# A change to a kernel

A Trainium2 kernel in Tile. Each change is traced through the code before it is run; then its result is given, and at the end why.

## The inputs

From the reference program:

~~~python
D_MODEL = 1024
BATCH = 1
SEQ = 256
DEPTH = 2
GDN_HEADS = D_MODEL // 256
GDN_DK = 128
GDN_DV = 128
GDN_CONV = 4
GDN_CHUNK = 64
MOBA_HEADS = D_MODEL // 128
MOBA_DH = 64
MOBA_BLOCK = 256
MOBA_TOPK = 3
MOBA_QCHUNK = 32
ROPE_DIMS = MOBA_DH // 4
ROPE_THETA = 500000.0
GDN_QK_W = GDN_HEADS * GDN_DK
GDN_V_W = GDN_HEADS * GDN_DV
MOBA_W = MOBA_HEADS * MOBA_DH
D_MIX = GDN_V_W + MOBA_W
IN_SPLITS = (GDN_QK_W, GDN_QK_W, GDN_V_W, GDN_HEADS, GDN_HEADS, GDN_V_W, MOBA_W, MOBA_W, MOBA_W)
N_IN = sum(IN_SPLITS)
D_FF = 256 * ((8 * D_MODEL // 3 + 255) // 256)
FFN_CONV = 3
DEEPNORM_ALPHA = (2 * DEPTH) ** 0.25
DEEPNORM_BETA = (8 * DEPTH) ** -0.25
LN_EPS = 1e-5
NORM_EPS = 1e-6
GRID_W = 64
CTX_LEN = 256
N_MIXERS = 2
RET_HEADS = 4
RET_QK_DIM = D_MODEL // RET_HEADS
RET_V_DIM = 2 * D_MODEL // RET_HEADS
RET_CHUNK = 128
NAT_HEAD_DIM = 32
NAT_HEADS = D_MODEL // NAT_HEAD_DIM
NAT_WIN_ROWS = 8
NAT_WIN_COLS = 16
MLP_HIDDEN = 4 * D_MODEL
ROPE_BASE = 10000.0
def setup_inputs(seed=0):
    out = dict(first_inputs(seed))
    for name, value in second_inputs(seed + 1).items():
        if name != "x":
            out[name + "_2"] = value
    return out
def setup_inputs(seed=0):
    import zlib
    import numpy as np
    out = dict(_drawn_inputs(seed))
    spreads = {}
    factors = {'gdn_norm_g': 8.0, 'ffn_conv_b': 8.0, 'ada_b_2': 3.209, 'nat_rpb_2': 64.0}
    for name, (base, spread) in spreads.items():
        noise = np.random.default_rng([zlib.crc32(name.encode()), seed]).standard_normal(out[name].shape)
        drawn = base * np.exp(spread * noise) if base else spread * noise
        out[name] = jnp.asarray(drawn.astype(out[name].dtype))
    for name, factor in factors.items():
        out[name] = (out[name] * factor).astype(out[name].dtype)
    return out
~~~

## The kernel

This version passes the check below. Parts that the changes do not touch are left out, as marked.

~~~python
from contextlib import ExitStack
import numpy as np
import concourse.bass as bass
import concourse.tile as tile
from concourse import mybir
F32 = mybir.dt.float32
F32R = mybir.dt.float32r
AF = mybir.ActivationFunctionType
ALU = mybir.AluOpType
PSUM = bass.MemoryType.PSUM
P = 128
T = 256
D = 1024
KT = 8
FF = 2816
ALPHA = 4.0 ** 0.25
NEG = -1.0e30
def f32(t):
    return t.bitcast(F32)
class K:
    def __init__(self, ctx, tc, a):
        self.ctx, self.tc, self.nc, self.a = ctx, tc, tc.nc, a
        self.uid = 0
        self.cp = ctx.enter_context(tc.tile_pool(name="cp", bufs=1))
        self.wbufs = 5
        self.wp = ctx.enter_context(tc.tile_pool(name="wp", bufs=self.wbufs))
        self.xp = ctx.enter_context(tc.tile_pool(name="xp", bufs=1))
        self.lp = ctx.enter_context(tc.tile_pool(name="lp", bufs=1))
        self.pa = ctx.enter_context(tc.tile_pool(name="pa", bufs=3, space=PSUM))
        self.pb = ctx.enter_context(tc.tile_pool(name="pb", bufs=4, space=PSUM))
        self.pc = ctx.enter_context(tc.tile_pool(name="pc", bufs=1, space=PSUM))
        self.todo, self.units, self.every = [], 0, 4
        self.act_set, self.act_load, self.act_group = None, None, []
    def act(self, out, src, func, **kw):
        tc = self.tc
        name = "silu_and_others" if func == AF.Silu else "natural_log_exp_and_others"
        order = mybir.DependencyInfo(mybir.DependencyClass.NoSync, mybir.DependencyReason.DATA)
        if name != self.act_set:
            load = self.nc.scalar.preload_act_table_set(name).ins
            for i in self.act_group:
                tc.add_manual_dep(load, i.name, order, reason="table")
            self.act_set, self.act_load, self.act_group = name, load, []
        i = self.nc.scalar.activation(out, src, func, **kw).ins
        tc.add_manual_dep(i, self.act_load.name, order, reason="table")
        self.act_group.append(i)
    def pace(self):
        self.units += 1
        if self.todo and self.units % self.every == 0:
            self.todo.pop(0)()
    def nm(self, s):
        self.uid += 1
        return f"{s}_{self.uid}"
    def const(self, name, shape):
        t = self.cp.tile(list(shape), F32, name=self.nm(name), tag=name)
        self.nc.gpsimd.dma_start(t, self.a[name])
        return t
    def psa(self):
        return self.pa.tile([P, 512], F32, name=self.nm("psa"), tag="psa")
    def psb(self):
        return self.pb.tile([P, 512], F32, name=self.nm("psb"), tag="psb")
    def wunit(self, src, k, c):
        nc, wp = self.nc, self.wp
        n = k * c
        self.pace()
        raw = wp.tile([P, 1024], F32, name=self.nm("wr"), tag="wr", bufs=4)
        v = lambda t: t[:, :n].rearrange("p (k c) -> p k c", k=k)
        nc.sync.dma_start(v(raw), src)
        h = wp.tile([P, 1024], F32R, name=self.nm("wh"), tag="wh", bufs=self.wbufs)
        l = wp.tile([P, 1024], F32R, name=self.nm("wl"), tag="wl", bufs=self.wbufs)
        nc.scalar.activation(h[:, :n], raw[:, :n], AF.Copy)
        nc.vector.tensor_tensor(l[:, :n], raw[:, :n], f32(h[:, :n]), op=ALU.subtract)
        return v(h), v(l)
    def split(self, h, l, src):
        self.nc.scalar.activation(h, src, AF.Copy)
        self.nc.vector.tensor_tensor(l, src, f32(h), op=ALU.subtract)
    def mm_cm(self, tiles, xh, xl, ks, first=True, last=True):
        mm = self.nc.tensor.matmul
        nk = len(ks)
        for i in range(nk + 1):
            if i < nk:
                for wh, wl, ps, s, e in tiles:
                    mm(ps, wh(ks[i][0]), xh(ks[i][1]), start=first and s and i == 0, stop=False)
                    mm(ps, wl(ks[i][0]), xh(ks[i][1]), start=False, stop=False)
            if i > 0:
                for wh, wl, ps, s, e in tiles:
                    mm(ps, wh(ks[i - 1][0]), xl(ks[i - 1][1]), start=False, stop=last and e and i == nk)
    def gemm(self, groups, nk, xh, xl, w0=0, apart=False):
        for k0 in range(0, nk, 4):
            kk = min(4, nk - k0)
# ... lines 90 to 104 left out
    def banks(self, m, ntok):
        outs = []
        per = 512 // ntok
        for i in range(m):
            if i % per == 0:
                b = self.psa()
            outs.append((b[:, (i % per) * ntok:(i % per + 1) * ntok], i % per == 0, i % per == per - 1 or i == m - 1))
        return outs
    def proj_cm(self, w, col0, ntiles, xh, xl, consume, ntok=T, nk=KT, w0=0):
        for j in range(0, ntiles, 2):
            outs = self.banks(2, ntok)
            self.gemm([(w, col0 + j * P, outs)], nk, xh, xl, w0=w0, apart=j + 2 == ntiles)
            for i in range(2):
                consume(j + i, outs[i][0])
    def proj_tm(self, w, col0, xh, xl, consume, tts):
        mm = self.nc.tensor.matmul
        ps = [self.psa() if i < 2 else self.psb() for i in range(len(tts))]
        for u in range(4):
            src = w[2 * u * P:(2 * u + 2) * P, col0:col0 + 512].rearrange("(k p) c -> p k c", p=P)
            h, l = self.wunit(src, 2, 512)
            for i, t in enumerate(tts):
                ts = slice(t * P, (t + 1) * P)
                for k in range(2):
                    kk = 2 * u + k
                    mm(ps[i], xh[:, kk, ts], h[:, k], start=kk == 0, stop=False)
                    mm(ps[i], xh[:, kk, ts], l[:, k], start=False, stop=False)
                    mm(ps[i], xl[:, kk, ts], h[:, k], start=False, stop=kk == KT - 1)
        for i, t in enumerate(tts):
            consume(t, ps[i])
    def ln_begin(self, s):
        r1 = self.lp.tile([P, T], F32, name=self.nm("r1"), tag="r1" + s)
        r2 = self.lp.tile([P, T], F32, name=self.nm("r2"), tag="r2" + s)
        return r1, r2
    def ln_add(self, st, r, n):
        nc = self.nc
        r1, r2 = st
        if n == 0:
            nc.scalar.activation(r2, r, AF.Square)
            nc.gpsimd.tensor_scalar(r1, r, 1.0, None, op0=ALU.mult)
        else:
            sq = self.lp.tile([P, T], F32, name=self.nm("sq"), tag="sq", bufs=2)
            nc.scalar.activation(sq, r, AF.Square)
            nc.vector.tensor_tensor(r1, r1, r, op=ALU.add)
            nc.vector.tensor_tensor(r2, r2, sq, op=ALU.add)
    def ln_stats(self, st, scale_ones, eps):
        nc = self.nc
        r1, r2 = st
        ps = self.psb()
        nc.tensor.matmul(ps[:, :T], scale_ones, r1, start=True, stop=True)
        nc.tensor.matmul(ps[:, T:], scale_ones, r2, start=True, stop=True)
        mean = self.lp.tile([P, T], F32, name=self.nm("mean"), tag="mean")
        rstd = self.lp.tile([P, T], F32, name=self.nm("rstd"), tag="rstd")
        m2 = self.lp.tile([P, T], F32, name=self.nm("m2"), tag="sq", bufs=2)
        nc.scalar.activation(m2, ps[:, :T], AF.Square)
        nc.vector.tensor_tensor(rstd, ps[:, T:], m2, op=ALU.subtract)
        nc.scalar.activation(mean, ps[:, :T], AF.Copy)
        self.rsqrt(rstd, rstd, eps)
        return mean, rstd
    def rsqrt(self, out, src, eps):
        nc = self.nc
        self.act(out, src, AF.Ln, bias=eps)
        self.act(out, out, AF.Exp, scale=-0.5)
    def ln_apply(self, r, mean, rstd, g, n):
        nc = self.nc
        nc.vector.tensor_tensor(r, r, mean, op=ALU.subtract)
        nc.vector.scalar_tensor_tensor(r, r, g[:, n:n + 1], rstd, op0=ALU.mult, op1=ALU.mult)
    def consts1(self):
        self.ident = self.const("ident", (P, P))
        self.ut = self.const("ut", (P, P))
        self.ones = self.const("ones", (P, P))
        self.onesd = self.cp.tile([P, P], F32, name="onesd")
        self.onesv = self.cp.tile([P, P], F32, name="onesv")
        self.nc.vector.memset(self.onesd, 1.0 / D)
        self.nc.vector.memset(self.onesv, 1.0 / P)
        self.eps5 = self.cp.tile([P, 1], F32, name="eps5")
        self.eps6 = self.cp.tile([P, 1], F32, name="eps6")
        self.nc.vector.memset(self.eps5, 1e-5)
        self.nc.vector.memset(self.eps6, 1e-6)
    def ada_begin(self):
        nc, a = self.nc, self.a
        self.pk2 = self.const("pk2", (P, 72))
        self.adab = self.const("adab", (P, 96))
        cc = self.const("cc", (P, 2 * KT))
        self.sc32 = self.cp.tile([P, KT, 32], F32, name="sc32")
        nc.vector.memset(self.sc32, 0.0)
        self.act(self.sc32[:, :, 0:2], cc.rearrange("p (k m) -> p k m", m=2), AF.Silu)
        self.mod = self.cp.tile([P, 2, 2, 48], F32, name="mod")
        self.todo = [lambda i=i, g=g, k=k: self.ada_step(i, g, k) for i in range(2) for g in range(3) for k in range(KT)]
    def ada_step(self, i, g, k):
        nc = self.nc
        if k == 0:
            self.ada_ps = self.pc.tile([P, 512], F32, name=self.nm("adp"), tag="adp")
        for q in range(2):
            raw = self.wp.tile([P, 1024], F32, name=self.nm("wr"), tag="wr", bufs=4)
            c0 = g * 2048 + q * 1024
            nc.sync.dma_start(raw, self.a["ada_w"][i, k * P:(k + 1) * P, c0:c0 + 1024])
            for j in range(2):
                jj = 2 * q + j
                nc.tensor.matmul(self.ada_ps[32 * jj:32 * jj + 32], self.sc32[:, k], raw[:, 512 * j:512 * j + 512],
                                 start=k == 0, stop=k == KT - 1)
        if k == KT - 1:
            rows = self.wp.tile([P, 1024], F32, name=self.nm("adr"), tag="wr", bufs=4)[:, 0:512]
            nc.scalar.activation(rows, self.ada_ps, AF.Copy)
            pt = self.pc.tile([P, 512], F32, name=self.nm("adt"), tag="adp")
            for b in range(4):
                nc.tensor.transpose(pt[:, b * P:(b + 1) * P], rows[:, b * P:(b + 1) * P], self.ident)
            v = pt.rearrange("p (b j m) -> p b j m", b=4, j=4)
            for m in range(2):
                ab = self.adab[:, 48 * i + 16 * g:48 * i + 16 * g + 16].rearrange("p (j b) -> p b j", j=4)
                o = self.mod[:, i, m, 16 * g:16 * g + 16].rearrange("p (j b) -> p b j", j=4)
                nc.vector.tensor_tensor(o, v[:, :, :, m], ab, op=ALU.add)
            if g == 2:
                for q in (8, 32):
                    nc.vector.tensor_scalar(self.mod[:, i, :, q:q + 8], self.mod[:, i, :, q:q + 8], 1.0, None, op0=ALU.add)
    def mods(self, i, m):
        return [self.mod[:, i, m, 8 * q:8 * q + 8] for q in range(6)]
    def block1(self, stop):
        nc, tc, a = self.nc, self.tc, self.a
        self.x2 = self.xp.tile([P, KT, 2 * T], F32, name="x2")
        self.xh2 = self.xp.tile([P, KT, 2 * T], F32R, name="xh2")
        self.xl2 = self.xp.tile([P, KT, 2 * T], F32R, name="xl2")
        self.x, self.xh, self.xl = (t[:, :, T:] for t in (self.x2, self.xh2, self.xl2))
        for k in range(0, KT, 2):
            nc.sync.dma_start(self.x[:, k:k + 2], a["xT"][k * P:(k + 2) * P].rearrange("(k p) t -> p k t", p=P))
            self.split(self.xh[:, k:k + 2], self.xl[:, k:k + 2], self.x[:, k:k + 2])
        with ExitStack() as es:
            self.c1 = es.enter_context(tc.tile_pool(name="c1", bufs=1))
            c1 = {}
            for name, shape in (("mts", (P, 7, P)), ("dmask", (P, P)), ("cmask", (P, 256)),
                                ("ropec", (P, T)), ("ropes", (P, T)), ("roper", (P, P))):
                c1[name] = self.c1.tile(list(shape), F32, name=name)
                nc.gpsimd.dma_start(c1[name], a[name])
            self.k1 = c1
            for layer in range(2):
                self.hybrid(layer, stop == 1 and layer == 1)
    def hybrid(self, L, final):
        nc, tc, a = self.nc, self.tc, self.a
        pk = self.c1.tile([P, 265], F32, name=self.nm("pk"), tag="pk", bufs=2)
        nc.gpsimd.dma_start(pk, a["pk1"][L])
        cw = pk[:, 0:48].rearrange("p (n j) -> p n j", j=4)
        self.pk = dict(cw=cw, alog=pk[:, 48:52], dtb=pk[:, 52:56], ng=pk[:, 56:57],
                       g1=pk[:, 57:65], b1=pk[:, 65:73], g2=pk[:, 73:81], b2=pk[:, 81:89],
                       fw=pk[:, 89:221].rearrange("p (n j) -> p n j", j=3), fb=pk[:, 221:265])
        with tc.tile_pool(name=self.nm("mx"), bufs=1) as mp:
            self.mixer(L, mp)
        with tc.tile_pool(name=self.nm("ff"), bufs=1) as fp:
            self.ffn(L, fp, final)
    def mixer(self, L, mp):
        nc, a, pk, c1 = self.nc, self.a, self.pk, self.k1
        w = a["w_in"][L]
        xh, xl = self.xh, self.xl
        t_ = lambda shape, name, **kw: mp.tile(list(shape), F32, name=self.nm(name), tag=name, **kw)
        t2 = lambda name: mp.tile([P, 4, P], F32, name=self.nm(name), tag="t2", bufs=9)
        t1 = lambda name: mp.tile([P, T], F32, name=self.nm(name), tag="t1", bufs=6)
        V, S, G, PE = nc.vector, nc.scalar, nc.gpsimd, nc.tensor
        mixh, mixl = self.xh2[:, :, :T], self.xl2[:, :, :T]
        wab = t_((P, KT, 8), "wab")
        nc.sync.dma_start(wab, a["wab"][L])
        wabh = mp.tile([P, KT, 8], F32R, name=self.nm("wabh"), tag="wabh")
        wabl = mp.tile([P, KT, 8], F32R, name=self.nm("wabl"), tag="wabl")
        self.split(wabh, wabl, wab)
        pab = self.psb()
        X = (lambda k: xh[:, k, :], lambda k: xl[:, k, :])
        M = (lambda k: mixh[:, k, :], lambda k: mixl[:, k, :])
        self.mm_cm([(lambda k: wabh[:, k], lambda k: wabl[:, k], pab[:8, :T], True, True)],
                   *X, [(k, k) for k in range(KT)])
        lg = t_((8, T), "lg")
        S.activation(lg, pab[:8, :T], AF.Copy)
        qk = mp.tile([P, 4, 2, T], F32, name=self.nm("qk"), tag="b8")
        vT = mp.tile([P, 4, T], F32, name=self.nm("vT"), tag="a4")
        def conv(n, ps):
            cw = pk["cw"][:, n, :]
            y = t1("cy")
            S.activation(y, ps, AF.Copy, scale=cw[:, 3:4])
            for j in (2, 1, 0):
                s = 3 - j
                V.scalar_tensor_tensor(y[:, s:], ps[:, :T - s], cw[:, j:j + 1], y[:, s:], op0=ALU.mult, op1=ALU.add)
            dst = qk[:, n, 0] if n < 4 else qk[:, n - 4, 1] if n < 8 else vT[:, n - 8]
            self.act(dst, y, AF.Silu)
        self.proj_cm(w, 0, 12, *X, conv)
        zT = t_((P, 4, T), "zT")
        self.proj_cm(w, 1544, 4, *X, lambda n, ps: self.act(zT[:, n], ps, AF.Silu))
        pt = self.psb()
        for c in range(2):
            PE.transpose(pt[:, c * 8:c * 8 + 8], lg[:, c * P:(c + 1) * P], self.ident[:8, :8])
        ptv = pt[:, :16].rearrange("p (c m) -> p c m", m=8)
        sp = t_((P, 2, 4), "sp")
# ... lines 292 to 297 left out
        for c in range(2):
            V.tensor_tensor(sp[:, c], ptv[:, c, 0:4], pk["dtb"], op=ALU.add)
        self.act(beta, ptv[:, :, 4:8], AF.Exp, scale=-1.0)
        self.act(nea, pk["alog"], AF.Exp)
        V.scalar_tensor_tensor(e1, sp, -1.0, sp, op0=ALU.mult, op1=ALU.max)
        self.act(e1, e1, AF.Exp, scale=-1.0)
        V.tensor_scalar(u1, e1, 1.0, None, op0=ALU.add)
        self.act(l1, u1, AF.Ln)
        V.tensor_scalar(u1, u1, -1.0, 1e-30, op0=ALU.add, op1=ALU.add)
        V.reciprocal(u1, u1)
# ... lines 308 to 335 left out
        DT = [t2("DT") for c in range(2)]
        ATT = [t_((P, 4, P), f"ATT{c}") for c in range(2)]
        INV = [t_((P, 4, P), f"INV{c}") for c in range(2)]
        INT = [t_((P, 4, P), f"INT{c}") for c in range(2)]
        vb = [t_((P, 4, P), f"vb{c}") for c in range(2)]
        at = [t_((P, 4, P), f"at{c}") for c in range(2)]
        def amask(c, s):
            am = t2("am")
            (V if s < 2 else G).tensor_tensor(am, at[c], c1["mts"][:, s:s + 1, :].broadcast_to([P, 4, P]), op=ALU.mult)
            return am
# ... lines 346 to 411 left out
        S.activation(nw, v3(pw), AF.Copy, scale=-1.0)
# ... lines 413 to 417 left out
        st = t2("st")
# ... lines 419 to 444 left out
        qr = mp.tile([P, 4, T], F32, name=self.nm("qr"), tag="a4")
        kv = mp.tile([P, 8, T], F32, name=self.nm("kv"), tag="b8")
        kr = kv[:, 0:4]
        vm = kv[:, 4:8].rearrange("p (t a) c -> p t (a c)", t=2)
        def rope(dst):
            def f(n, ps):
                d = dst[:, n]
                S.activation(d, ps, AF.Copy)
                pr = self.psb()
                PE.matmul(pr[:, :T], c1["roper"], d, start=True, stop=True)
                tm = t1("rt")
                V.tensor_tensor(tm, pr[:, :T], c1["ropes"], op=ALU.mult)
                G.tensor_tensor(d, d, c1["ropec"], op=ALU.mult)
                V.tensor_tensor(d, d, tm, op=ALU.add)
            return f
# ... lines 460 to 483 left out
        def turn(h):
# ... lines 485 to 492 left out
            if i == 0:
                return
            po = self.psb()
            for i in range(2):
                hp = slice(64 * i, 64 * i + 64)
                vc = slice(j * P + 64 * i, j * P + 64 * i + 64)
                pT = live[2 * j + i]
                PE.matmul(po[hp, 0:P], vm[:, 0, vc], pT[:, 0:P], start=True, stop=True)
                PE.matmul(po[hp, P:T], vm[:, 0, vc], pT[:, P:2 * P], start=True, stop=False)
                PE.matmul(po[hp, P:T], vm[:, 1, vc], pT[:, 2 * P:3 * P], start=False, stop=True)
            self.split(mixh[:, 4 + j], mixl[:, 4 + j], po[:, :T])
        scores(0)
        for h in range(8):
            if h < 7:
                scores(h + 1)
            turn(h)
        st_ = self.ln_begin("")
        def resid(n, ps):
            V.scalar_tensor_tensor(self.x[:, n], self.x[:, n], ALPHA, ps, op0=ALU.mult, op1=ALU.add)
            self.ln_add(st_, self.x[:, n], n)
        self.proj_cm(a["w_out"][L], 0, KT, *M, resid)
        self.ln_finish(st_, self.x, pk["g1"], self.emit_plain(pk["b1"]))
    def ln_finish(self, st_, x, g, emit):
        mean, rstd = self.ln_stats(st_, self.onesd, self.eps5)
        for n in range(KT):
            self.ln_apply(x[:, n], mean, rstd, g, n)
            emit(n, x[:, n])
    def emit_plain(self, b):
        nc = self.nc
        def f(n, x):
            nc.scalar.activation(self.xh[:, n], x, AF.Identity, bias=b[:, n:n + 1])
            nc.vector.tensor_scalar(x, x, b[:, n:n + 1], None, op0=ALU.add)
            nc.vector.tensor_tensor(self.xl[:, n], x, f32(self.xh[:, n]), op=ALU.subtract)
        return f
    def emit_mod(self, b, sh, sc, xh, xl, keep=True):
        nc = self.nc
        if b is not None:
            bs = self.lp.tile([P, KT], F32, name=self.nm("bs"), tag="bs", bufs=4)
            ba = self.lp.tile([P, KT], F32, name=self.nm("ba"), tag="ba", bufs=4)
            nc.vector.tensor_tensor(bs, b, sc, op=ALU.mult)
            nc.vector.tensor_tensor(bs, bs, sh, op=ALU.add)
            nc.vector.tensor_scalar(ba, b, ALPHA, None, op0=ALU.mult)
        else:
            bs = sh
        def f(n, x):
            m = self.lp.tile([P, T], F32, name=self.nm("md"), tag="md", bufs=2)
            nc.vector.tensor_scalar(m, x, sc[:, n:n + 1], bs[:, n:n + 1], op0=ALU.mult, op1=ALU.add)
            self.split(xh[:, n], xl[:, n], m)
            if keep:
                if b is not None:
                    nc.gpsimd.tensor_scalar(x, x, ALPHA, ba[:, n:n + 1], op0=ALU.mult, op1=ALU.add)
                else:
                    nc.gpsimd.tensor_scalar(x, x, ALPHA, None, op0=ALU.mult)
        return f
    def emit_last(self, b):
        def f(n, x):
            self.nc.vector.tensor_scalar(x, x, b[:, n:n + 1], None, op0=ALU.add)
            self.nc.sync.dma_start(self.out[n * P:(n + 1) * P], x)
        return f
    def ffn(self, L, fp, final):
        nc, a, pk = self.nc, self.a, self.pk
        V, S = nc.vector, nc.scalar
        w = a["w_up"][L]
        hh = fp.tile([P, 22, T], F32R, name=self.nm("hh"), tag="hh")
        hl = fp.tile([P, 22, T], F32R, name=self.nm("hl"), tag="hl")
        t_ = lambda shape, name, **kw: fp.tile(list(shape), F32, name=self.nm(name), tag=name, **kw)
        X = (lambda k: self.xh[:, k], lambda k: self.xl[:, k])
        for j in range(0, 22, 2):
            o = [self.banks(2, T) for _ in range(2)]
            self.gemm([(w, half * FF + j * P, o[half]) for half in range(2)], KT, *X)
            for i in range(2):
                y = []
                for half in range(2):
                    n = half * 22 + j + i
                    ps = o[half][i][0]
                    yt = t_((P, T), f"fy{half}", bufs=2)
                    S.activation(yt, ps, AF.Identity, scale=pk["fw"][:, n, 2:3], bias=pk["fb"][:, n:n + 1])
                    for jj in (1, 0):
                        s = 2 - jj
                        V.scalar_tensor_tensor(yt[:, s:], ps[:, :T - s], pk["fw"][:, n, jj:jj + 1], yt[:, s:], op0=ALU.mult, op1=ALU.add)
                    y.append(yt)
                self.act(y[0], y[0], AF.Silu)
                V.tensor_tensor(y[0], y[0], y[1], op=ALU.mult)
                self.split(hh[:, j + i], hl[:, j + i], y[0])
        w = a["w_down"][L]
        st_ = self.ln_begin("")
        def resid(n, ps):
            V.scalar_tensor_tensor(self.x[:, n], self.x[:, n], ALPHA, ps, op0=ALU.mult, op1=ALU.add)
            self.ln_add(st_, self.x[:, n], n)
        self.proj_cm(w, 0, KT, lambda k: hh[:, k], lambda k: hl[:, k], resid, nk=22)
        self.ln_finish(st_, self.x, pk["g2"], self.emit_plain(pk["b2"]) if L == 0 else self.emit_last(pk["b2"]) if final
                       else self.emit_mod(pk["b2"], *self.mods(0, 0)[:2], self.xh, self.xl))
    def lnp(self, i, j):
        o = 32 * i + 16 * j
        return self.pk2[:, o:o + 8], self.pk2[:, o + 8:o + 16]
    def add_resid(self, streams, n, ps, last):
        for sl, g, st in streams:
            x = self.x2[:, n, sl]
            o = 0 if len(streams) == 1 else sl.start
            self.nc.vector.scalar_tensor_tensor(x, ps[:, o:o + T], g[:, n:n + 1], x, op0=ALU.mult, op1=ALU.add)
            if last:
                self.ln_add(st, x, n)
    def block2(self):
        nc, tc, a = self.nc, self.tc, self.a
        C, Lt = slice(0, T), slice(T, 2 * T)
        v2 = lambda sl: (self.xh2[:, :, sl], self.xl2[:, :, sl])
        nc.scalar.dma_start(self.x2[:, :, C], a["ctxT"].rearrange("(k p) t -> p k t", p=P))
        em = self.emit_mod(None, *self.mods(0, 1)[:2], *v2(C))
        for n in range(KT):
            em(n, self.x2[:, n, C])
        st = [(C, self.mods(0, 1)[2], self.ln_begin("c")), (Lt, self.mods(0, 0)[2], self.ln_begin(""))]
        with tc.tile_pool(name="rw", bufs=1) as rw:
            self.retention(rw, st)
        for m, (sl, _, s) in ((1, st[0]), (0, st[1])):
            g, b = self.lnp(0, 0)
            self.ln_finish(s, self.x2[:, :, sl], g, self.emit_mod(b, *self.mods(0, m)[3:5], *v2(sl)))
        st = [(C, self.mods(0, 1)[5], self.ln_begin("c")), (Lt, self.mods(0, 0)[5], self.ln_begin(""))]
        with tc.tile_pool(name="m0", bufs=1) as mp:
            self.mlp(mp, 0, st)
        for m, (sl, _, s) in ((1, st[0]), (0, st[1])):
            g, b = self.lnp(0, 1)
            self.ln_finish(s, self.x2[:, :, sl], g, self.emit_mod(b, *self.mods(1, m)[0:2], *v2(sl), keep=m == 0))
        st = [(Lt, self.mods(1, 0)[2], self.ln_begin(""))]
        with tc.tile_pool(name="nt", bufs=1) as np_:
            self.neighbours(np_, st)
        g, b = self.lnp(1, 0)
        self.ln_finish(st[0][2], self.x2[:, :, Lt], g, self.emit_mod(b, *self.mods(1, 0)[3:5], *v2(Lt)))
        st = [(Lt, self.mods(1, 0)[5], self.ln_begin(""))]
        with tc.tile_pool(name="m1", bufs=1) as mp:
            self.mlp(mp, 1, st)
        g, b = self.lnp(1, 1)
        self.ln_finish(st[0][2], self.x2[:, :, Lt], g, self.emit_last(b))
    def retention(self, rw, streams):
        nc, a = self.nc, self.a
        V, S, G, PE = nc.vector, nc.scalar, nc.gpsimd, nc.tensor
        w_ = lambda shape, name: rw.tile(list(shape), F32, name=self.nm(name), tag=name)
        X = (lambda k: self.xh2[:, k], lambda k: self.xl2[:, k])
        w = a["ret_w_in"]
        rope = w_((P, 4, T), "rope")
        nc.gpsimd.dma_start(rope, a["rope2"])
        onesv = w_((P, P), "ones512")
        V.memset(onesv, 1.0 / 512)
        wd = w_((P, 4, 2, 384), "wd")
        lg = w_((P, 8), "lg")
        with self.tc.tile_pool(name="rs", bufs=1) as sp:
            dm = sp.tile([P, 4, 640], F32, name="dm")
            nc.gpsimd.dma_start(dm, a["rdist"])
            self.act(lg, self.pk2[:, 64:72], AF.Exp)
            V.tensor_scalar(lg, lg, -1.0, None, op0=ALU.mult)
            for h in range(4):
                e = []
                for d in range(2):
                    t = sp.tile([P, 640], F32, name=self.nm("ed"), tag="ed", bufs=3)
                    V.scalar_tensor_tensor(t, dm[:, 2 * d], lg[:, 4 * d + h:4 * d + h + 1], dm[:, 2 * d + 1], op0=ALU.mult, op1=ALU.add)
                    self.act(t, t, AF.Exp)
                    e.append(t)
                V.tensor_tensor(wd[:, h, 0], e[0][:, 0:384], e[1][:, 256:640], op=ALU.add)
                V.tensor_tensor(wd[:, h, 1], e[0][:, 256:640], e[1][:, 0:384], op=ALU.add)
                V.tensor_scalar(wd[:, h], wd[:, h], 1.0 / 16, None, op0=ALU.mult)
        with self.tc.tile_pool(name="rt", bufs=1) as rp:
            self.ret_heads(rp, w, X, rope, onesv, wd, streams)
    def ret_heads(self, rp, w, X, rope, onesv, wd, streams):
        nc, a = self.nc, self.a
        V, S, G, PE = nc.vector, nc.scalar, nc.gpsimd, nc.tensor
        t_ = lambda shape, name, **kw: rp.tile(list(shape), F32, name=self.nm(name), tag=name, **kw)
        def roped(dst):
            def f(n, ps):
                d = dst[:, n]
                S.activation(d[:, :T], ps[:, :T], AF.Copy)
                tm = t_((P, T), "rtm", bufs=2)
                V.tensor_tensor(d[:, T:], ps[:, T:], rope[:, 2 * n], op=ALU.mult)
                V.tensor_tensor(tm[:64], ps[64:, T:], rope[64:, 2 * n + 1], op=ALU.mult)
                V.tensor_tensor(tm[64:], ps[:64, T:], rope[:64, 2 * n + 1], op=ALU.mult)
                V.tensor_tensor(d[:, T:], d[:, T:], tm, op=ALU.add)
            return f
        for h in range(4):
# ... lines 669 to 709 left out
            oh = rp.tile([P, 4, 512], F32R, name=self.nm("oh"), tag="oh")
            ol = rp.tile([P, 4, 512], F32R, name=self.nm("ol"), tag="ol")
            def gate(n, ps):
                sg = t_((P, 512), "sg", bufs=2)
                self.act(sg, ps, AF.Silu)
                V.tensor_tensor(o[:, n], o[:, n], mean, op=ALU.subtract)
                V.tensor_tensor(o[:, n], o[:, n], rstd, op=ALU.mult)
                V.tensor_tensor(o[:, n], o[:, n], sg, op=ALU.mult)
                self.split(oh[:, n], ol[:, n], o[:, n])
# ... lines 719 to 721 left out
    def mlp(self, mp, i, streams):
        nc, a = self.nc, self.a
        ntok = T * len(streams)
        off = 0 if len(streams) == 2 else T
        X = (lambda k: self.xh2[:, k, off:], lambda k: self.xl2[:, k, off:])
        for c in range(4):
            hh = mp.tile([P, 8, ntok], F32R, name=self.nm("hh"), tag="hh", bufs=2)
            hl = mp.tile([P, 8, ntok], F32R, name=self.nm("hl"), tag="hl", bufs=2)
            def act(n, ps):
                y = mp.tile([P, ntok], F32, name=self.nm("y"), tag="y", bufs=3)
                nc.scalar.activation(y, ps, AF.Relu)
                nc.scalar.activation(hh[:, n], y, AF.Square)
                nc.vector.tensor_tensor(y, y, y, op=ALU.mult)
                nc.vector.tensor_tensor(hl[:, n], y, f32(hh[:, n]), op=ALU.subtract)
            self.proj_cm(a["mlp_w1"][i], 1024 * c, 8, *X, act, ntok=ntok)
            self.proj_cm(a["mlp_w2"][i], 0, KT, lambda k: hh[:, k], lambda k: hl[:, k],
                         lambda n, ps: self.add_resid(streams, n, ps, c == 3), ntok=ntok, w0=8 * c)
    def neighbours(self, rp, streams):
        nc, a = self.nc, self.a
        V, S, G, PE = nc.vector, nc.scalar, nc.gpsimd, nc.tensor
        t_ = lambda shape, name, **kw: rp.tile(list(shape), F32, name=self.nm(name), tag=name, **kw)
        r_ = lambda shape, name, **kw: rp.tile(list(shape), F32R, name=self.nm(name), tag=name, **kw)
# ... lines 744 to 747 left out
        bias = [t_((P, 768), f"bias{i}") for i in range(nb)]
# ... lines 749 to 751 left out
            def put(t, ps, c=c):
                S.activation(v[:, t, 512 * c:512 * c + 512], ps, AF.Copy)
            self.proj_tm(w, 2048 + 512 * c, self.xh2, self.xl2, put, (0, 1, 2, 3))
        scale = 32.0 ** -0.5
# ... lines 756 to 758 left out
            def getq(n, ps):
                S.activation(qh[:, n], ps, AF.Copy, scale=scale)
                V.scalar_tensor_tensor(ql[:, n], ps, scale, f32(qh[:, n]), op0=ALU.mult, op1=ALU.subtract)
# ... lines 762 to 814 left out
def chan(v, n):
    return np.ascontiguousarray(np.asarray(v).reshape(n, P).T)
def constants():
# ... lines 818 to 847 left out
    r2 = np.zeros((P, 4, T), f)
    for n, pos in enumerate((t // 64, t % 64)):
        ang = (pos.astype(f)[None, :] * inv[:, None]).astype(f).astype(np.float64)
        r2[:, 2 * n] = np.tile(np.cos(ang), (2, 1))
# ... lines 852 to 861 left out
def layout(i):
# ... lines 863 to 868 left out
    pk = np.zeros((2, P, 265), np.float32)
    for L in range(2):
# ... lines 871 to 876 left out
        pk[L, :, 89:221] = g["ffn_conv_w"][L].reshape(3, 44, P).transpose(2, 1, 0).reshape(P, 132)
        pk[L, :, 221:265] = chan(g["ffn_conv_b"][L], 44)
    o["pk1"] = pk
    o["ctxT"] = np.ascontiguousarray(g["ctx_2"][0].T)
    o["cc"] = np.stack([chan(g["c_2"][0], KT), chan(g["c_ctx_2"], KT)], -1).reshape(P, 2 * KT)
    o["adab"] = np.concatenate([chan(g["ada_b_2"][i], 48) for i in range(2)], 1)
    pk2 = [chan(g[n][i, j], KT) for i in range(2) for j in range(2) for n in ("ln_g_2", "ln_b_2")]
# ... lines 884 to 886 left out
    o["nat_w_in"], o["nat_w_o"] = g["nat_w_in_2"][0], g["nat_w_o_2"][0]
    r2, c, m, kc = np.meshgrid(np.arange(2), np.arange(64), np.arange(6), np.arange(64), indexing="ij")
    start = np.clip(c - 8, 0, 48)
    inside = (kc >= start) & (kc < start + 16)
    b = g["nat_rpb_2"][0][:, m + 5 - r2, np.clip(kc - c + 15, 0, 30)]
    o["nbias"] = np.ascontiguousarray(np.where(inside[None], b, np.float32(NEG)).reshape(32, P, 384).astype(np.float32))
    return o
def tile_kernel(tc, a, out, stop=None):
    with ExitStack() as ctx:
        k = K(ctx, tc, a)
        k.out = out
        k.consts1()
        k.ada_begin()
        k.block1(stop)
        if stop != 1:
            k.block2()
def kernel(**inputs):
    import concourse.bacc as _bacc
    from concourse.bass_utils import run_bass_kernel_spmd as _run
    arrays = {f"in_{n}_dram": v for n, v in layout(inputs).items()}
    nc = _bacc.Bacc("TRN2", target_bir_lowering=False, num_devices=1)
    a = {n[3:-5]: nc.dram_tensor(n, v.shape, mybir.dt.from_np(v.dtype), kind="ExternalInput").ap()
         for n, v in arrays.items()}
    out = nc.dram_tensor("out_0_dram", (D, T), F32, kind="ExternalOutput").ap()
    with tile.TileContext(nc) as tc:
        tile_kernel(tc, a, out)
    r = _run(nc, [arrays], core_ids=[0])
    return np.ascontiguousarray(r.results[0]["out_0_dram"].T)[None]
~~~

## The check

Each version is built for the chip and then run in the instruction-level simulator with its race detector on. The run must end, and the outputs must be finite and agree with the reference within bounds. A version can fail by a data race, a semaphore race, a deadlock, NaN or inf, wrong values, a read of memory that it has not written, or a refusal by the build. The simulator fills memory that was never written with NaN and refuses most reads of bytes that still belong to an earlier tile. Tile gives a tile its slot at its first write; tiles of one tag take their slots in the order in which the code first writes them, while other ready work may be reordered; a deadlock over slots is found when the kernel is built.

## Change 1, to the kernel above

~~~diff
--- before.py
+++ after.py
@@ -30,6 +30,7 @@
         self.pb = ctx.enter_context(tc.tile_pool(name="pb", bufs=4, space=PSUM))
         self.pc = ctx.enter_context(tc.tile_pool(name="pc", bufs=1, space=PSUM))
         self.todo, self.units, self.every = [], 0, 4
+        self.pre = []
         self.act_set, self.act_load, self.act_group = None, None, []
     def act(self, out, src, func, **kw):
         tc = self.tc
@@ -45,14 +46,18 @@
         self.act_group.append(i)
     def pace(self):
         self.units += 1
+        if self.units > 2:
+            for _ in range(2):
+                if self.pre:
+                    self.pre.pop(0)()
         if self.todo and self.units % self.every == 0:
             self.todo.pop(0)()
     def nm(self, s):
         self.uid += 1
         return f"{s}_{self.uid}"
-    def const(self, name, shape):
-        t = self.cp.tile(list(shape), F32, name=self.nm(name), tag=name)
-        self.nc.gpsimd.dma_start(t, self.a[name])
+    def const(self, name, shape, pool=None):
+        t = (pool or self.cp).tile(list(shape), F32, name=self.nm(name), tag=name)
+        self.pre.append(lambda: self.nc.sync.dma_start(t, self.a[name]))
         return t
     def psa(self):
         return self.pa.tile([P, 512], F32, name=self.nm("psa"), tag="psa")
@@ -134,44 +139,44 @@
     def ln_begin(self, s):
         r1 = self.lp.tile([P, T], F32, name=self.nm("r1"), tag="r1" + s)
         r2 = self.lp.tile([P, T], F32, name=self.nm("r2"), tag="r2" + s)
-        return r1, r2
+        return [r1, r2, None, None]
     def ln_add(self, st, r, n):
         nc = self.nc
-        r1, r2 = st
+        r1, r2 = st[:2]
         if n == 0:
             nc.scalar.activation(r2, r, AF.Square)
-            nc.gpsimd.tensor_scalar(r1, r, 1.0, None, op0=ALU.mult)
+            st[2] = r
+            return
+        sq = self.lp.tile([P, T], F32, name=self.nm("sq"), tag="sq", bufs=3)
+        nc.scalar.activation(sq, r, AF.Square)
+        if n < KT - 1:
+            nc.vector.tensor_tensor(r1, st[2] if n == 1 else r1, r, op=ALU.add)
+            nc.vector.tensor_tensor(r2, r2, sq, op=ALU.add)
         else:
-            sq = self.lp.tile([P, T], F32, name=self.nm("sq"), tag="sq", bufs=2)
-            nc.scalar.activation(sq, r, AF.Square)
-            nc.vector.tensor_tensor(r1, r1, r, op=ALU.add)
-            nc.vector.tensor_tensor(r2, r2, sq, op=ALU.add)
+            st[2:] = r, sq
     def ln_stats(self, st, scale_ones, eps):
         nc = self.nc
-        r1, r2 = st
         ps = self.psb()
-        nc.tensor.matmul(ps[:, :T], scale_ones, r1, start=True, stop=True)
-        nc.tensor.matmul(ps[:, T:], scale_ones, r2, start=True, stop=True)
-        mean = self.lp.tile([P, T], F32, name=self.nm("mean"), tag="mean")
+        mean, msq = ps[:, :T], ps[:, T:]
+        nc.tensor.matmul(mean, scale_ones, st[0], start=True, stop=False)
+        nc.tensor.matmul(msq, scale_ones, st[1], start=False, stop=False)
+        nc.tensor.matmul(mean, scale_ones, st[2], start=False, stop=False)
+        nc.tensor.matmul(msq, scale_ones, st[3], start=False, stop=True)
         rstd = self.lp.tile([P, T], F32, name=self.nm("rstd"), tag="rstd")
-        m2 = self.lp.tile([P, T], F32, name=self.nm("m2"), tag="sq", bufs=2)
-        nc.scalar.activation(m2, ps[:, :T], AF.Square)
-        nc.vector.tensor_tensor(rstd, ps[:, T:], m2, op=ALU.subtract)
-        nc.scalar.activation(mean, ps[:, :T], AF.Copy)
+        m2 = self.lp.tile([P, T], F32, name=self.nm("m2"), tag="sq", bufs=3)
+        nc.scalar.activation(m2, mean, AF.Square)
+        nc.vector.tensor_tensor(rstd, msq, m2, op=ALU.subtract)
         self.rsqrt(rstd, rstd, eps)
         return mean, rstd
     def rsqrt(self, out, src, eps):
         nc = self.nc
         self.act(out, src, AF.Ln, bias=eps)
         self.act(out, out, AF.Exp, scale=-0.5)
-    def ln_apply(self, r, mean, rstd, g, n):
-        nc = self.nc
-        nc.vector.tensor_tensor(r, r, mean, op=ALU.subtract)
-        nc.vector.scalar_tensor_tensor(r, r, g[:, n:n + 1], rstd, op0=ALU.mult, op1=ALU.mult)
     def consts1(self):
         self.ident = self.const("ident", (P, P))
         self.ut = self.const("ut", (P, P))
-        self.ones = self.const("ones", (P, P))
+        self.ones = self.cp.tile([P, P], F32, name="ones")
+        self.nc.vector.memset(self.ones, 1.0)
         self.onesd = self.cp.tile([P, P], F32, name="onesd")
         self.onesv = self.cp.tile([P, P], F32, name="onesv")
         self.nc.vector.memset(self.onesd, 1.0 / D)
@@ -182,14 +187,15 @@
         self.nc.vector.memset(self.eps6, 1e-6)
     def ada_begin(self):
         nc, a = self.nc, self.a
+        cc = self.const("cc", (P, 2 * KT))
         self.pk2 = self.const("pk2", (P, 72))
         self.adab = self.const("adab", (P, 96))
-        cc = self.const("cc", (P, 2 * KT))
         self.sc32 = self.cp.tile([P, KT, 32], F32, name="sc32")
         nc.vector.memset(self.sc32, 0.0)
-        self.act(self.sc32[:, :, 0:2], cc.rearrange("p (k m) -> p k m", m=2), AF.Silu)
         self.mod = self.cp.tile([P, 2, 2, 48], F32, name="mod")
-        self.todo = [lambda i=i, g=g, k=k: self.ada_step(i, g, k) for i in range(2) for g in range(3) for k in range(KT)]
+        def begin():
+            self.act(self.sc32[:, :, 0:2], cc.rearrange("p (k m) -> p k m", m=2), AF.Silu)
+        self.todo = [begin] + [lambda i=i, g=g, k=k: self.ada_step(i, g, k) for i in range(2) for g in range(3) for k in range(KT)]
     def ada_step(self, i, g, k):
         nc = self.nc
         if k == 0:
@@ -232,15 +238,15 @@
             c1 = {}
             for name, shape in (("mts", (P, 7, P)), ("dmask", (P, P)), ("cmask", (P, 256)),
                                 ("ropec", (P, T)), ("ropes", (P, T)), ("roper", (P, P))):
-                c1[name] = self.c1.tile(list(shape), F32, name=name)
-                nc.gpsimd.dma_start(c1[name], a[name])
+                c1[name] = self.const(name, shape, self.c1)
             self.k1 = c1
+            self.ada_begin()
             for layer in range(2):
                 self.hybrid(layer, stop == 1 and layer == 1)
     def hybrid(self, L, final):
         nc, tc, a = self.nc, self.tc, self.a
         pk = self.c1.tile([P, 265], F32, name=self.nm("pk"), tag="pk", bufs=2)
-        nc.gpsimd.dma_start(pk, a["pk1"][L])
+        nc.sync.dma_start(pk, a["pk1"][L])
         cw = pk[:, 0:48].rearrange("p (n j) -> p n j", j=4)
         self.pk = dict(cw=cw, alog=pk[:, 48:52], dtb=pk[:, 52:56], ng=pk[:, 56:57],
                        g1=pk[:, 57:65], b1=pk[:, 65:73], g2=pk[:, 73:81], b2=pk[:, 81:89],
@@ -258,18 +264,8 @@
         t1 = lambda name: mp.tile([P, T], F32, name=self.nm(name), tag="t1", bufs=6)
         V, S, G, PE = nc.vector, nc.scalar, nc.gpsimd, nc.tensor
         mixh, mixl = self.xh2[:, :, :T], self.xl2[:, :, :T]
-        wab = t_((P, KT, 8), "wab")
-        nc.sync.dma_start(wab, a["wab"][L])
-        wabh = mp.tile([P, KT, 8], F32R, name=self.nm("wabh"), tag="wabh")
-        wabl = mp.tile([P, KT, 8], F32R, name=self.nm("wabl"), tag="wabl")
-        self.split(wabh, wabl, wab)
-        pab = self.psb()
         X = (lambda k: xh[:, k, :], lambda k: xl[:, k, :])
         M = (lambda k: mixh[:, k, :], lambda k: mixl[:, k, :])
-        self.mm_cm([(lambda k: wabh[:, k], lambda k: wabl[:, k], pab[:8, :T], True, True)],
-                   *X, [(k, k) for k in range(KT)])
-        lg = t_((8, T), "lg")
-        S.activation(lg, pab[:8, :T], AF.Copy)
         qk = mp.tile([P, 4, 2, T], F32, name=self.nm("qk"), tag="b8")
         vT = mp.tile([P, 4, T], F32, name=self.nm("vT"), tag="a4")
         def conv(n, ps):
@@ -284,6 +280,16 @@
         self.proj_cm(w, 0, 12, *X, conv)
         zT = t_((P, 4, T), "zT")
         self.proj_cm(w, 1544, 4, *X, lambda n, ps: self.act(zT[:, n], ps, AF.Silu))
+        wab = t_((P, KT, 8), "wab")
+        nc.sync.dma_start(wab, a["wab"][L])
+        wabh = mp.tile([P, KT, 8], F32R, name=self.nm("wabh"), tag="wabh")
+        wabl = mp.tile([P, KT, 8], F32R, name=self.nm("wabl"), tag="wabl")
+        self.split(wabh, wabl, wab)
+        pab = self.psb()
+        self.mm_cm([(lambda k: wabh[:, k], lambda k: wabl[:, k], pab[:8, :T], True, True)],
+                   *X, [(k, k) for k in range(KT)])
+        lg = t_((8, T), "lg")
+        S.activation(lg, pab[:8, :T], AF.Copy)
         pt = self.psb()
         for c in range(2):
             PE.transpose(pt[:, c * 8:c * 8 + 8], lg[:, c * P:(c + 1) * P], self.ident[:8, :8])
@@ -511,42 +517,46 @@
             V.scalar_tensor_tensor(self.x[:, n], self.x[:, n], ALPHA, ps, op0=ALU.mult, op1=ALU.add)
             self.ln_add(st_, self.x[:, n], n)
         self.proj_cm(a["w_out"][L], 0, KT, *M, resid)
-        self.ln_finish(st_, self.x, pk["g1"], self.emit_plain(pk["b1"]))
-    def ln_finish(self, st_, x, g, emit):
+        self.ln_finish(st_, self.x, self.emit_plain(pk["g1"], pk["b1"]))
+    def ln_finish(self, st_, x, emit):
+        nc = self.nc
         mean, rstd = self.ln_stats(st_, self.onesd, self.eps5)
         for n in range(KT):
-            self.ln_apply(x[:, n], mean, rstd, g, n)
+            nc.vector.tensor_tensor(x[:, n], x[:, n], mean, op=ALU.subtract)
+            nc.vector.tensor_tensor(x[:, n], x[:, n], rstd, op=ALU.mult)
             emit(n, x[:, n])
-    def emit_plain(self, b):
+    def emit_plain(self, g, b):
         nc = self.nc
         def f(n, x):
-            nc.scalar.activation(self.xh[:, n], x, AF.Identity, bias=b[:, n:n + 1])
-            nc.vector.tensor_scalar(x, x, b[:, n:n + 1], None, op0=ALU.add)
+            nc.scalar.activation(self.xh[:, n], x, AF.Identity, scale=g[:, n:n + 1], bias=b[:, n:n + 1])
+            nc.vector.tensor_scalar(x, x, g[:, n:n + 1], b[:, n:n + 1], op0=ALU.mult, op1=ALU.add)
             nc.vector.tensor_tensor(self.xl[:, n], x, f32(self.xh[:, n]), op=ALU.subtract)
         return f
-    def emit_mod(self, b, sh, sc, xh, xl, keep=True):
+    def emit_mod(self, g, b, sh, sc, xh, xl, keep=True):
         nc = self.nc
-        if b is not None:
-            bs = self.lp.tile([P, KT], F32, name=self.nm("bs"), tag="bs", bufs=4)
-            ba = self.lp.tile([P, KT], F32, name=self.nm("ba"), tag="ba", bufs=4)
+        c_ = lambda name: self.lp.tile([P, KT], F32, name=self.nm(name), tag="mc", bufs=12)
+        gs, bs, ga, ba = sc, sh, None, None
+        if g is not None:
+            gs, bs, ga, ba = c_("gs"), c_("bs"), c_("ga"), c_("ba")
+            nc.vector.tensor_tensor(gs, g, sc, op=ALU.mult)
             nc.vector.tensor_tensor(bs, b, sc, op=ALU.mult)
             nc.vector.tensor_tensor(bs, bs, sh, op=ALU.add)
+            nc.vector.tensor_scalar(ga, g, ALPHA, None, op0=ALU.mult)
             nc.vector.tensor_scalar(ba, b, ALPHA, None, op0=ALU.mult)
-        else:
-            bs = sh
         def f(n, x):
             m = self.lp.tile([P, T], F32, name=self.nm("md"), tag="md", bufs=2)
-            nc.vector.tensor_scalar(m, x, sc[:, n:n + 1], bs[:, n:n + 1], op0=ALU.mult, op1=ALU.add)
-            self.split(xh[:, n], xl[:, n], m)
+            nc.scalar.activation(xh[:, n], x, AF.Identity, scale=gs[:, n:n + 1], bias=bs[:, n:n + 1])
+            nc.vector.tensor_scalar(m, x, gs[:, n:n + 1], bs[:, n:n + 1], op0=ALU.mult, op1=ALU.add)
+            nc.vector.tensor_tensor(xl[:, n], m, f32(xh[:, n]), op=ALU.subtract)
             if keep:
-                if b is not None:
-                    nc.gpsimd.tensor_scalar(x, x, ALPHA, ba[:, n:n + 1], op0=ALU.mult, op1=ALU.add)
+                if g is not None:
+                    nc.gpsimd.tensor_scalar(x, x, ga[:, n:n + 1], ba[:, n:n + 1], op0=ALU.mult, op1=ALU.add)
                 else:
                     nc.gpsimd.tensor_scalar(x, x, ALPHA, None, op0=ALU.mult)
         return f
-    def emit_last(self, b):
+    def emit_last(self, g, b):
         def f(n, x):
-            self.nc.vector.tensor_scalar(x, x, b[:, n:n + 1], None, op0=ALU.add)
+            self.nc.scalar.activation(x, x, AF.Identity, scale=g[:, n:n + 1], bias=b[:, n:n + 1])
             self.nc.sync.dma_start(self.out[n * P:(n + 1) * P], x)
         return f
     def ffn(self, L, fp, final):
@@ -580,8 +590,9 @@
             V.scalar_tensor_tensor(self.x[:, n], self.x[:, n], ALPHA, ps, op0=ALU.mult, op1=ALU.add)
             self.ln_add(st_, self.x[:, n], n)
         self.proj_cm(w, 0, KT, lambda k: hh[:, k], lambda k: hl[:, k], resid, nk=22)
-        self.ln_finish(st_, self.x, pk["g2"], self.emit_plain(pk["b2"]) if L == 0 else self.emit_last(pk["b2"]) if final
-                       else self.emit_mod(pk["b2"], *self.mods(0, 0)[:2], self.xh, self.xl))
+        gb = pk["g2"], pk["b2"]
+        self.ln_finish(st_, self.x, self.emit_plain(*gb) if L == 0 else self.emit_last(*gb) if final
+                       else self.emit_mod(*gb, *self.mods(0, 0)[:2], self.xh, self.xl))
     def lnp(self, i, j):
         o = 32 * i + 16 * j
         return self.pk2[:, o:o + 8], self.pk2[:, o + 8:o + 16]
@@ -596,32 +607,28 @@
         nc, tc, a = self.nc, self.tc, self.a
         C, Lt = slice(0, T), slice(T, 2 * T)
         v2 = lambda sl: (self.xh2[:, :, sl], self.xl2[:, :, sl])
-        nc.scalar.dma_start(self.x2[:, :, C], a["ctxT"].rearrange("(k p) t -> p k t", p=P))
-        em = self.emit_mod(None, *self.mods(0, 1)[:2], *v2(C))
+        nc.sync.dma_start(self.x2[:, :, C], a["ctxT"].rearrange("(k p) t -> p k t", p=P))
+        em = self.emit_mod(None, None, *self.mods(0, 1)[:2], *v2(C))
         for n in range(KT):
             em(n, self.x2[:, n, C])
         st = [(C, self.mods(0, 1)[2], self.ln_begin("c")), (Lt, self.mods(0, 0)[2], self.ln_begin(""))]
         with tc.tile_pool(name="rw", bufs=1) as rw:
             self.retention(rw, st)
         for m, (sl, _, s) in ((1, st[0]), (0, st[1])):
-            g, b = self.lnp(0, 0)
-            self.ln_finish(s, self.x2[:, :, sl], g, self.emit_mod(b, *self.mods(0, m)[3:5], *v2(sl)))
+            self.ln_finish(s, self.x2[:, :, sl], self.emit_mod(*self.lnp(0, 0), *self.mods(0, m)[3:5], *v2(sl)))
         st = [(C, self.mods(0, 1)[5], self.ln_begin("c")), (Lt, self.mods(0, 0)[5], self.ln_begin(""))]
         with tc.tile_pool(name="m0", bufs=1) as mp:
             self.mlp(mp, 0, st)
         for m, (sl, _, s) in ((1, st[0]), (0, st[1])):
-            g, b = self.lnp(0, 1)
-            self.ln_finish(s, self.x2[:, :, sl], g, self.emit_mod(b, *self.mods(1, m)[0:2], *v2(sl), keep=m == 0))
+            self.ln_finish(s, self.x2[:, :, sl], self.emit_mod(*self.lnp(0, 1), *self.mods(1, m)[0:2], *v2(sl), keep=m == 0))
         st = [(Lt, self.mods(1, 0)[2], self.ln_begin(""))]
         with tc.tile_pool(name="nt", bufs=1) as np_:
             self.neighbours(np_, st)
-        g, b = self.lnp(1, 0)
-        self.ln_finish(st[0][2], self.x2[:, :, Lt], g, self.emit_mod(b, *self.mods(1, 0)[3:5], *v2(Lt)))
+        self.ln_finish(st[0][2], self.x2[:, :, Lt], self.emit_mod(*self.lnp(1, 0), *self.mods(1, 0)[3:5], *v2(Lt)))
         st = [(Lt, self.mods(1, 0)[5], self.ln_begin(""))]
         with tc.tile_pool(name="m1", bufs=1) as mp:
             self.mlp(mp, 1, st)
-        g, b = self.lnp(1, 1)
-        self.ln_finish(st[0][2], self.x2[:, :, Lt], g, self.emit_last(b))
+        self.ln_finish(st[0][2], self.x2[:, :, Lt], self.emit_last(*self.lnp(1, 1)))
     def retention(self, rw, streams):
         nc, a = self.nc, self.a
         V, S, G, PE = nc.vector, nc.scalar, nc.gpsimd, nc.tensor
@@ -896,7 +903,6 @@
         k = K(ctx, tc, a)
         k.out = out
         k.consts1()
-        k.ada_begin()
         k.block1(stop)
         if stop != 1:
             k.block2()
~~~

### Trace

1. The hunks in order.
- `__init__`: new list `self.pre`.
- `pace`, `const`: constant loads become deferred lambdas on `nc.sync`, two popped per `pace` call once `units > 2`, ahead of the `todo` pop.
- `ln_begin`, `ln_add`, `ln_stats`: tag `sq` goes to 3 slots; chunk 7 is summed by matmul; four matmuls in one `psb` bank; `mean` stays in PSUM; `ln_apply` is removed.
- `consts1`: `ones` comes from a memset.
- `ada_begin`: `cc` is queued first; the Silu into `sc32` becomes `todo[0]`.
- `block1`: the six `c1` tiles use `const`; `ada_begin` is called here.
- `hybrid`: `pk` loads on `nc.sync`.
- `mixer`: the `wab`/`pab`/`lg` block moves below the two `proj_cm` calls.
- `ln_finish`, `emit_*`: `g` is folded into the emits; new tag `mc`, 12 slots.
- `ffn`, `block2`, `tile_kernel`: call sites follow; `ctxT` loads on `nc.sync`.

2. The contents of `self.pre`. `consts1` appends `ident`, `ut` (entries 1, 2). `block1` appends `mts`, `dmask`, `cmask`, `ropec`, `ropes`, `roper` (3 to 8). `ada_begin` then appends `cc`, `pk2`, `adab` (9, 10, 11). Each lambda closes over the `t` and `name` of its own `const` call, so the bindings are right. No `pace` call runs before the list is complete, since `wunit` is the only printed caller and the first one comes in `mixer`.

3. `pace` by hand, with `every = 4`.
- `units` 1, 2: `self.units > 2` is false; nothing is popped.
- `units` 3: `ident`, `ut`.
- `units` 4: `mts`, `dmask`; then `4 % 4 == 0` pops `todo[0]`, which is `begin`.
- `units` 5: `cmask`, `ropec`.
- `units` 6: `ropes`, `roper`.
- `units` 7: `cc`, `pk2`.
- `units` 8: `adab`; then `ada_step(0, 0, 0)`.

The body of `gemm` is left out; the order above depends only on the count in `pace`.

4. Who writes `cc` before its first read? The read is `self.act(self.sc32[:, :, 0:2], cc.rearrange("p (k m) -> p k m", m=2), AF.Silu)`, traced at unit 4. The only writer is `self.nc.sync.dma_start(t, self.a[name])` for entry 9, traced at unit 7. No memset covers `cc`; the memset in `ada_begin` is for `sc32`. Placing `cc` first inside `ada_begin` would have made it entry 3, loaded at unit 4 just ahead of `begin`, had `ada_begin` still run right after `consts1`. The removed `k.ada_begin()` line and the new call after the `c1` loop put six entries in front of it.

5. Can the scheduler repair the order? Dependencies follow the order in which the code is traced. A read traced before the write has no earlier writer to depend on, and the DMA becomes a write after that read. The manual edges in `act` tie the activation only to the table load. So ScalarE reads 16 floats on each of 128 partitions of a tile that nothing has written, and that has not reached the first write at which it gets its slot. The builder's treatment of such a read is not printed. On the printed lines this is a read of memory never written, on every schedule. If the read went through, Silu of the NaN fill would enter `sc32[:, :, 0:2]`, then `ada_ps`, `mod` and the output.

6. The other deferred constants. `adab` is first read in `ada_step` at `k == KT - 1`: `todo` index 8, unit 36, well after unit 8. `ident` is read by the `lg` transposes after both projections. The first `proj_cm` alone has 6 trips, each with weight units, so unit 3 is long past. The printed reads of `mts`, `roper`, `ropes`, `ropec` and `pk2` come later still. The readers of `ut`, `dmask` and `cmask` are left out.

7. Does the longer `todo` finish in time? It holds 49 entries, the last popped at unit 196. `mods(0, 0)` at the end of `block1` needs entries up to 24, unit 100. The weights `w_up` and `w_down` hold 1024×5632 + 2816×1024 = 8,650,752 elements, and a unit carries at most 128×1024 = 131,072, giving at least 66 units per layer. The printed mixer projections (16 + 8 column tiles of 1024×128) add at least 24. Two layers give at least 180, past unit 100. `mods(1, ·)` is first read after `retention` and `mlp`, and `mlp` 0 alone adds 64 units, past 196.

8. The new `ln_add`. At n = 0, `r2 = x0²` and `st[2] = x0`. At n = 1, `r1 = x0 + x1`, the first write of `r1`. For n = 2 to 6 both sums grow. At n = 7, `st[2:] = r, sq`. Is `x[:, 0]` still intact at n = 1? Each `resid` or `add_resid` call writes only chunk n, so it is. In `add_resid` the call is gated by `last`, so it runs once per chunk.

9. The four matmuls in `ln_stats`. The Trainium skill (PSUM — Partial Sum Buffer) states that the first-flagged matmul clears the written bits of the whole bank on the quadrants it writes, and that an unflagged matmul overwrites where the bit is clear and adds where it is set. Matmul 1 clears the bank and writes columns 0 to 255. Matmul 2 finds columns 256 to 511 clear and overwrites. Matmuls 3 and 4 add. The columns are disjoint and only the first carries `start=True`, so both sums are complete.

10. Slots of `sq` with two streams. After n = 7 the context stream holds one slot and the latent stream another. `m2` of the context takes the third. It and the context's `sq` are released once that stream's `ln_stats` has run, so the latent `m2` finds room. The peak is 3 of 3.

11. `mean` in PSUM. `tensor_tensor(x[:, n], x[:, n], mean, ...)` has one PSUM input, as does `tensor_tensor(rstd, msq, m2, ...)`; VectorE allows one. ScalarE reads the bank for `m2`, and the VectorE read of `msq` depends on `m2`, which orders the two. The later reads of `mean` are on VectorE, and Tile serialises two engines on one bank. The bank is held through 8 subtracts that need no new `psb` slot out of 4.

12. The emits. With normalised x, `(x·g + b)·sc + sh = x·gs + bs` for `gs = g·sc`, `bs = b·sc + sh`, and the kept value is `x·ga + ba`. `xl = m − xh` makes the pair sum to `m`. `Identity` with `[128, 1]` fp32 scale and bias is already used in `ffn`, and the GpSimd operands lie in SBUF. Each `emit_mod` takes 4 `mc` tiles, released after its own loop, so 12 slots suffice. The moved `wab` block still writes `lg` before the transposes read it, and the DMAs moved to `nc.sync` are fp32 to fp32 without a cast.

13. Weighing. Steps 6 to 12 close. Steps 3 to 5 leave one fault, certain on every schedule and met at the fourth weight unit: `begin` reads `cc` three units before its load is traced. NaN in `sc32` would only follow from that read. The forecast is a failure by a read of memory that was never written.

Verdict before the run: it reads memory that it has not written, or goes out of bounds (chance of passing: 3 in 100).

### Result

The version read memory that it had not written, or went out of bounds.

~~~text
RuntimeError: Attempt to read data for sbuf tensor cc_9_112 (id: 22) accessed memory that's uninitialized
~~~

## Trying a fix

Step 4 found this fault: `cc_9_112` is the ninth constant named, hence entry 9 of `self.pre`, loaded at unit 7 but read by `begin` at unit 4. The load has to be traced first; calling `ada_begin` before the `c1` loop makes it entry 3 and keeps the deferral.

~~~diff
--- before.py
+++ after.py
@@ -236,4 +236,5 @@
         with ExitStack() as es:
             self.c1 = es.enter_context(tc.tile_pool(name="c1", bufs=1))
+            self.ada_begin()
             c1 = {}
             for name, shape in (("mts", (P, 7, P)), ("dmask", (P, P)), ("cmask", (P, 256)),
@@ -241,5 +242,4 @@
                 c1[name] = self.const(name, shape, self.c1)
             self.k1 = c1
-            self.ada_begin()
             for layer in range(2):
                 self.hybrid(layer, stop == 1 and layer == 1)
~~~

Unit 3 loads `ident` and `ut`; unit 4 loads `cc` and `pk2` and only then pops `begin`, so the Silu waits for its DMA. `adab` moves to unit 5 and `roper`, the last, to unit 8. The first projection alone likely has 12 units, so the mixer's reads stay behind. Tiles and slots keep their sizes. What remains is a fault in the left-out users of the rewritten norm helpers; this weighs lightly. Chance of passing: 88 in 100.

The patched version passed the check.

The run confirms that tracing the load of `cc` at unit 4, ahead of `begin`, cures the fault in the simulator; the patched version was not run on a chip. The deferral and the unit of `begin` stay; only the six `c1` loads move behind `cc`, `pk2` and `adab`. Keeping `k.ada_begin()` after `k.consts1()` in `tile_kernel` would give the same queue. The 12 units of the first projection rest on the left-out `gemm`.

## Why change 1 failed

Tile draws dependencies from each tile's traced access history, so a read traced before the write has no writer to wait on. Before the change, `const` issued its DMA at once, ahead of the Silu in `ada_begin`, and that order protected the read.

A chip would be harmed too (not run): nothing makes the Silu wait for the load, so stale SBUF bytes could enter `sc32`, `mod` and the output.

The trace in hindsight. Steps 3 to 5 decided it. One detail of step 12 does not hold: not each `emit_mod` takes 4 `mc` tiles, since the call with `g` set to `None` at the start of `block2` takes none; the conclusion that 12 slots suffice stands. The result settles the doubt of step 5: the read is reported as one of uninitialized memory, before any NaN reaches the output. The patched version differs only in where `ada_begin` is called, and it passed, so the conclusions of steps 8 to 12 hold in the simulator. Steps 6 and 7 rested on the left-out `gemm` for the number of `wunit` calls, and step 6 left the readers of `ut`, `dmask` and `cmask` unseen. The trace named no second fault, and none showed.

To carry over. When constant loads move into a queue drained by a counter, count for each queued tile the call at which its load is traced against the call at which its first reader is traced, and where both fall in one call check the order inside it, above all where a second queue holds that reader and a moved call changes the queue order.
